# A change to a kernel

A Trainium2 kernel in Tile. Each change is traced through the code before it is run; then its result is given, and at the end why.

## The inputs

From the reference program:

~~~python
D_MODEL = 2048
BATCH = 1
SEQ = 256
DEPTH = 1
CTX_LEN = 256
GRID_W = 64
SSM_EXPAND = 2
D_INNER = SSM_EXPAND * D_MODEL
SSM_HEAD_DIM = 64
SSM_HEADS = D_INNER // SSM_HEAD_DIM
SSM_GROUPS = 8
HEADS_PER_GROUP = SSM_HEADS // SSM_GROUPS
SSM_STATE = 128
SSM_CONV = 5
CHUNK = 128
CONV_DIM = D_INNER + 2 * SSM_GROUPS * SSM_STATE
D_CF = D_MODEL
CF_KERNEL = 31
D_FF = -(-8 * D_MODEL // (3 * 256)) * 256
EPS = 1e-6
OFF_Z = D_INNER
OFF_XBC = OFF_Z + CONV_DIM
OFF_DT = OFF_XBC + 2 * SSM_HEADS
OFF_GLU = OFF_DT + 2 * D_CF
D_IN_TOTAL = OFF_GLU + 2 * D_MODEL
kernel_name = "hybrid_ssd_conformer_dit_block"
_first_inputs = setup_inputs
_narrow_inputs = setup_inputs
~~~

The reference program's inputs, by name, type and shape:

~~~text
x: float32 [1, 256, 2048]
c: float32 [1, 2048]
ctx: float32 [1, 256, 2048]
c_ctx: float32 [2048]
w_mod: float32 [1, 2048, 12288]
b_mod: float32 [1, 12288]
norm_mix: float32 [1, 2048]
w_in: float32 [1, 2048, 18560]
ssm_conv_w: float32 [1, 5, 6144]
ssm_conv_b: float32 [1, 6144]
dt_bias: float32 [1, 2, 64]
a_log: float32 [1, 2, 64]
d_skip: float32 [1, 64]
ssm_norm: float32 [1, 4096]
cf_conv_w: float32 [1, 31, 2048]
cf_conv_b: float32 [1, 2048]
cf_ln_g: float32 [1, 2048]
cf_ln_b: float32 [1, 2048]
w_proj_a: float32 [1, 4096, 2048]
w_proj_b: float32 [1, 2048, 2048]
w_out: float32 [1, 2048, 2048]
norm_ffn: float32 [1, 2048]
w_ffn_gate: float32 [1, 2048, 5632]
w_ffn_up: float32 [1, 2048, 5632]
w_ffn_down: float32 [1, 5632, 2048]
norm_final: float32 [2048]
~~~

## The kernel

This version passes the check below. Parts that the changes do not touch are left out, as marked.

~~~python
from contextlib import ExitStack
from itertools import chain
import concourse.bass as bass
import concourse.tile as tile
from concourse import mybir
from concourse.masks import make_identity
F32 = mybir.dt.float32
F32R = mybir.dt.float32r
AF = mybir.ActivationFunctionType
ALU = mybir.AluOpType
P = 128
D = 2048
KD = D // P
T = 256
DI = 4096
G = 8
OFF_Z = DI
OFF_B = OFF_Z + DI
OFF_C = OFF_B + 1024
OFF_XBC = OFF_Z + 6144
OFF_DT = OFF_XBC + 128
OFF_GLU = OFF_DT + 2 * D
DFF = 5632
KF = DFF // P
EPS = 1e-6
# ... lines 26 to 34 stand in the diff
        self.off = {}
        self.n = 0
    def add(self, name, ap):
        n = ap.shape[0]
        self.off[name] = self.n
        self.rows.append((ap, self.n, n))
        self.n += n
def block_kernel(tc, x, c, ctx_in, c_ctx, w_mod, b_mod, norm_mix, w_in, conv_w, conv_b, dt_bias,
                 a_log, d_skip, ssm_norm, cf_w, cf_b, ln_g, ln_b, w_pa, w_pb, w_out, norm_ffn,
                 w_gate, w_up, w_down, norm_final, out):
    nc = tc.nc
    top = ExitStack()
    with top:
        _block(top, tc, nc, x, c, ctx_in, c_ctx, w_mod, b_mod, norm_mix, w_in, conv_w, conv_b,
               dt_bias, a_log, d_skip, ssm_norm, cf_w, cf_b, ln_g, ln_b, w_pa, w_pb, w_out,
               norm_ffn, w_gate, w_up, w_down, norm_final, out)
def _block(top, tc, nc, x, c, ctx_in, c_ctx, w_mod, b_mod, norm_mix, w_in, conv_w, conv_b,
           dt_bias, a_log, d_skip, ssm_norm, cf_w, cf_b, ln_g, ln_b, w_pa, w_pb, w_out,
           norm_ffn, w_gate, w_up, w_down, norm_final, out):
    x, ctx_in, out = x[0], ctx_in[0], out[0]
    w_mod, w_in, w_pa, w_pb, w_out = w_mod[0], w_in[0], w_pa[0], w_pb[0], w_out[0]
    w_gate, w_up, w_down = w_gate[0], w_up[0], w_down[0]
    def pool(name, side="left", bufs=1, **kw):
        p = tc.tile_pool(name=name, bufs=bufs, side=side, **kw)
        return p
    cpool = top.enter_context(pool("cpool"))
    wpool = top.enter_context(pool("wpool"))
    dpool = top.enter_context(tc.tile_pool(name="dram", bufs=1, space=bass.MemoryType.DRAM))
    accp = top.enter_context(tc.tile_pool(name="accp", bufs=4, space=bass.MemoryType.PSUM))
    tpp = top.enter_context(tc.tile_pool(name="tpp", bufs=2, space=bass.MemoryType.PSUM))
    ssp = top.enter_context(tc.tile_pool(name="ssp", bufs=2, space=bass.MemoryType.PSUM))
# ... lines 66 to 72 stand in the diff
    def acc2():
        return [acc(), acc()]
    def tpb():
        return tpp.tile([P, 512], F32, tag="tp", name="tp")
    def ssb():
        return ssp.tile([P, 512], F32, tag="ss", name="ss")
    def w32(parts, n=UB):
        t = wpool.tile([P, UB], F32, tag="w32", name="w32", bufs=NW32)
        for view, src in parts:
            nc.sync.dma_start(out=view(t), in_=src)
        return t
    def split(t, n=UB):
        hi = wpool.tile([P, UB], F32R, tag="wh", name="wh", bufs=NWH)
        lo = wpool.tile([P, UB], F32R, tag="wl", name="wl", bufs=NWL)
        with tc.high_priority(offset=HP):
            A.copy(out=hi[:, :n], in_=t[:, :n])
            V.tensor_tensor(out=lo[:, :n], in0=t[:, :n], in1=hi[:, :n].bitcast(F32), op=ALU.subtract)
        return hi, lo
    def unit_cols(w, k0, nk, pieces):
        tot = sum(wd for _, wd in pieces)
        n = nk * tot
        parts = []
        o = 0
        for st, wd in pieces:
            src = w[k0 * P:(k0 + nk) * P, st:st + wd].rearrange("(k p) n -> p k n", p=P)
            parts.append((lambda t, o=o, wd=wd: t[:, :n].rearrange("p (k n) -> p k n", k=nk)[:, :, o:o + wd], src))
            o += wd
# ... lines 100 to 116 stand in the diff
                    E.matmul(o2, wj(hi, k), act(kofs + k)[:, :, :T], start=kofs + k == kbeg, stop=False)
                for k in range(nk):
                    E.matmul(o[:, :T], wj(lo, k), act(kofs + k)[:, 0, :T], start=False, stop=False)
                if last:
                    E.matmul(o2, wj(hi, nk - 1), act(kofs + nk - 1)[:, :, :T], start=kofs + nk - 1 == kbeg, stop=True)
    def fold(a, t):
        for j in range(2):
            A.copy(out=t[:, j, :], in_=a[j][:, T:])
            V.tensor_tensor(out=t[:, j, :], in0=t[:, j, :], in1=a[j][:, :T], op=ALU.add)
        return t
    ident = cpool.tile([P, P], F32, name="ident")
    make_identity(nc, ident)
    ones = cpool.tile([P, P], F32, name="ones")
    V.memset(ones, 1.0)
    eps_t = cpool.tile([P, 1], F32, name="eps_t")
    V.memset(eps_t, EPS)
    def mask(name, pm, fm, base, op):
        m = cpool.tile([P, P], F32, name=name)
        G_.affine_select(out=m, in_=ones, pattern=[[fm, P]], compare_op=op, fill=0.0, base=base,
# ... lines 136 to 143 left out
    vecs.add("cc", c_ctx.rearrange("(t p) -> t p", p=P))
# ... lines 145 to 158 left out
    vt = cpool.tile([P, nst * P], F32, name="vt")
    def vec(name, i=0):
        o = vecs.off[name] + i
        return vt[:, o:o + 1]
    def vecr(name, n, i=0):
        o = vecs.off[name] + i
# ... lines 165 to 174 stand in the diff
    hxa = lambda k: hx[:, k]
    pas = ExitStack()
    pa1 = pas.enter_context(pool("pa1", "right"))
    def xct():
        return pa1.tile([P, 512], F32, tag="xc", name="xc", bufs=8)
    def bt():
        return pa1.tile([P, 512], F32, tag="Bt", name="Bt", bufs=2)
    def ct():
        return pa1.tile([P, T], F32, tag="Ct", name="Ct", bufs=2)
    def conv(a, n, ti, o):
# ... lines 185 to 187 left out
        A.activation(out=o, in_=a, func=AF.Identity, scale=vec("conv_w", 2 * 48 + ti),
                     bias=vec("conv_b", ti))
        for tap in (0, 1, 3, 4):
            d = tap - 2
            lo_, hi_ = max(0, -d), T - max(0, d)
            V.scalar_tensor_tensor(out=ov[:, :, lo_:hi_], in0=pv[:, :, lo_ + d:hi_ + d],
                                   scalar=vec("conv_w", tap * 48 + ti), in1=ov[:, :, lo_:hi_],
                                   op0=ALU.mult, op1=ALU.add)
        A.activation(out=o, in_=o, func=AF.Silu)
# ... lines 197 to 203 stand in the diff
        v0 = dt_raw
        e0, s0, q0, p_ = (scr[:, i * 512:(i + 1) * 512] for i in range(4))
        A.activation(out=v0, in_=dt_raw, func=AF.Identity, bias=vec("dt_bias"))
        A.activation(out=e0, in_=v0, func=AF.Abs)
        A.activation(out=e0, in_=e0, func=AF.Exp, scale=-1.0)
        V.tensor_scalar(out=s0, in0=e0, scalar1=2.0, scalar2=None, op0=ALU.add)
        V.reciprocal(out=s0, in_=s0)
        V.tensor_tensor(out=s0, in0=s0, in1=e0, op=ALU.mult)
        V.tensor_tensor(out=q0, in0=s0, in1=s0, op=ALU.mult)
        V.tensor_scalar(out=p_, in0=q0, scalar1=1.0 / 17, scalar2=None, op0=ALU.mult)
        for m in (15, 13, 11, 9, 7, 5, 3):
            V.scalar_tensor_tensor(out=p_, in0=p_, scalar=1.0 / m, in1=q0, op0=ALU.add, op1=ALU.mult)
        V.scalar_tensor_tensor(out=p_, in0=p_, scalar=1.0, in1=s0, op0=ALU.add, op1=ALU.mult)
        V.tensor_scalar(out=v0, in0=v0, scalar1=0.0, scalar2=None, op0=ALU.max)
        V.scalar_tensor_tensor(out=v0, in0=p_, scalar=2.0, in1=v0, op0=ALU.mult, op1=ALU.add)
        A.activation(out=an, in_=vec("a_log"), func=AF.Exp)
        V.tensor_scalar(out=e0, in0=v0, scalar1=an, scalar2=-1.0, op0=ALU.mult, op1=ALU.mult)
        yield
        b = tpb()
        for i in range(4):
            E.transpose(out=b[:, i * P:(i + 1) * P], in_=v0[:, i * P:(i + 1) * P], identity=ident)
        dta = p_.rearrange("p (a b) -> p a b", a=4)
        V.tensor_copy(out=p_, in_=b)
        V.tensor_copy(out=dtT, in_=dta[:, 0:2, :])
        daT = s0.rearrange("p (a b) -> p a b", a=4)
        b = tpb()
        for i in range(4):
            E.transpose(out=b[:, i * P:(i + 1) * P], in_=e0[:, i * P:(i + 1) * P], identity=ident)
        V.tensor_copy(out=s0, in_=b)
        yield
        b = tpb()
        for i in range(2):
            E.matmul(b[0:64, i * P:(i + 1) * P], daT[:, i, 0:64], u_le, start=True, stop=True)
# ... lines 237 to 249 stand in the diff
        for i, terms in enumerate(slots):
            for n, (m, ch, dr) in enumerate(terms):
                E.matmul(b[:, i * 64:(i + 1) * 64], m, daT[:, ch, dr * 64:(dr + 1) * 64],
                         start=n == 0, stop=n == len(terms) - 1)
        A.activation(out=wx.rearrange("p a b -> p (a b)"), in_=b, func=AF.Exp)
        for i, (ch, dr) in enumerate([(2, 0), (3, 0), (2, 1), (3, 1), (0, 0), (1, 1)]):
            V.tensor_tensor(out=wx[:, i, :], in0=wx[:, i, :], in1=dta[:, ch, dr * 64:(dr + 1) * 64], op=ALU.mult)
    with pool("p0", "right") as p0:
        sil = p0.tile([P, KD, 32], F32, name="sil")
        sel = p0.tile([P, 2], F32, name="sel")
        G_.memset(sil, 0.0)
        V.tensor_copy(out=sel, in_=ident[:, 0:2])
        for j in range(1, 4):
            V.tensor_tensor(out=sel, in0=sel, in1=ident[:, 32 * j:32 * j + 2], op=ALU.add)
        sta = p0.tile([P, 2 * P], F32, name="sta")
        stb = p0.tile([P, 512], F32, tag="ev", name="ev", bufs=2)
# ... lines 266 to 268 left out
        for vi, (ap, o, n) in enumerate(vecs.rows):
# ... lines 270 to 275 left out
            if vi == 2:
                xt = []
                for i in range(4):
                    t = p0.tile([P, D], F32, tag="xt", name="xt", bufs=4)
                    src = (x if i < 2 else ctx_in)[(i % 2) * P:(i % 2 + 1) * P, :]
                    nc.sync.dma_start(out=t, in_=src)
                    xt.append(t)
        nc.gpsimd.dma_start(out=dsk, in_=d_skip[0].partition_broadcast(P))
        b = tpb()
        E.transpose(out=b[:, :P], in_=st[0], identity=ident)
        A.activation(out=sil[:, :, 0], in_=b[:, 0:KD], func=AF.Silu)
        A.activation(out=sil[:, :, 1], in_=b[:, KD:2 * KD], func=AF.Silu)
        V.tensor_copy(out=vt[:, 0:P], in_=b[:, 0:P])
        V.tensor_copy(out=silc, in_=sil[:, :, 0])
        def tables():
            for i0 in range(1, nst, 4):
                b = tpb()
# ... lines 293 to 296 left out
        def mod_units(k0, nk=2):
            fb = nk * P
            ru = UB // fb
            for v in range(2):
                b = ssb()
                for r0 in range(0, KD, ru):
                    src = w_mod[r0 * P:(r0 + ru) * P, v * D + k0 * P:v * D + k0 * P + fb]
                    r3 = lambda t: t.rearrange("p (r n) -> p r n", n=fb)
                    wt = r3(w32([(r3, src.rearrange("(r p) n -> p r n", p=P))]))
                    for r in range(ru):
                        rr = r0 + r
                        j = rr % 4
                        E.matmul(b[32 * j:32 * j + 32, :fb], sil[:, rr, :], wt[:, r, :], start=rr < 4,
                                 stop=rr >= KD - 4)
                    yield
                ev = p0.tile([P, 512], F32, tag="ev", name="ev", bufs=2)
                A.copy(out=ev[:, :fb], in_=b[:, :fb])
                b2 = tpb()
                for m in range(nk):
                    E.matmul(b2[:, 2 * m:2 * m + 2], ev[:, m * P:(m + 1) * P], sel, start=True, stop=True)
                V.tensor_tensor(out=(sh1, sc1)[v][:, k0:k0 + nk, :],
                                in0=b2[:, :2 * nk].rearrange("p (k j) -> p k j", j=2),
                                in1=vecr("b_mod", nk, v * KD + k0).unsqueeze(2).to_broadcast([P, nk, 2]),
                                op=ALU.add)
            s = sc1[:, k0:k0 + nk, :]
            V.scalar_tensor_tensor(out=s, in0=s, scalar=1.0,
                                   in1=vecr("norm_mix", nk, k0).unsqueeze(2).to_broadcast([P, nk, 2]),
                                   op0=ALU.add, op1=ALU.mult)
            for k in range(k0, k0 + nk):
                b = tpb()
                for i in range(4):
                    E.transpose(out=b[:, i * P:(i + 1) * P], in_=xt[i][:, k * P:(k + 1) * P], identity=ident)
                h = p0.tile([P, 512], F32, tag="h32", name="h32", bufs=3)
                V.tensor_tensor(out=h, in0=b, in1=rb, op=ALU.mult)
                xo = p0.tile([P, 512], F32, tag="ev", name="ev", bufs=2)[:, :T]
                A.copy(out=xo, in_=b[:, :T])
                nc.gpsimd.dma_start(out=xT_d[:, k, :], in_=xo)
                A.activation(out=h[:, :T], in_=h[:, :T], func=AF.Identity, scale=sc1[:, k, 0:1],
                             bias=sh1[:, k, 0:1])
                V.tensor_scalar(out=h[:, T:], in0=h[:, T:], scalar1=sc1[:, k, 1:2], scalar2=sh1[:, k, 1:2],
                                op0=ALU.mult, op1=ALU.add)
                A.copy(out=hx[:, k, 0, :], in_=h)
                V.tensor_tensor(out=hx[:, k, 1, :], in0=h, in1=hx[:, k, 0, :].bitcast(F32), op=ALU.subtract)
            yield
# ... lines 341 to 352 left out
        V.tensor_reduce(out=s4, in_=ss.rearrange("p (i j) -> p i j", j=4), op=ALU.add, axis=mybir.AxisListType.X)
        A.activation(out=s4, in_=s4, func=AF.Sqrt, scale=1.0 / D, bias=eps_t)
        V.reciprocal(out=s4, in_=s4)
        b = tpb()
        for i in range(4):
            dg = p0.tile([P, 512], F32, tag="h32", name="h32", bufs=3)
            V.tensor_scalar(out=dg[:, :P], in0=ident, scalar1=s4[:, i:i + 1], scalar2=None, op0=ALU.mult)
# ... lines 360 to 366 stand in the diff
        Bt0, Ct0 = bt(), ct()
        pairs = [([(OFF_XBC, P)], [dt_raw], [1]),
                 ([(OFF_Z, 256)], xts0[0:2], [1, 1]), ([(OFF_Z + 256, 256)], xts0[2:4], [1, 1]),
                 ([(OFF_B, P), (OFF_C, P)], [Bt0, Ct0], [1, 0]),
                 ([(OFF_Z + 512, 256)], xts0[4:6], [1, 1]), ([(OFF_Z + 768, 256)], xts0[6:8], [1, 1])]
        sums = []
        def sumt():
            if len(sums) % 4 == 0:
                t = p0.tile([P, D], F32, tag="xt", name="xt", bufs=4)
                sums.extend(t[:, i * 512:(i + 1) * 512] for i in range(4))
            return sums.pop(0)
# ... lines 378 to 385 stand in the diff
                    left -= take
                    for _ in range(take):
                        next(mg, None)
                ac = [acc() for _ in parts]
                hi, lo = unit_cols(w_in, k0, nk, pieces)
                mm_unit(ac, hi, lo, nk, k0, k0 + nk, wide, hxa, kbeg=k0)
                for j, pt in enumerate(parts):
                    a = ac[j] if wide[j] else ac[j][:, :T]
                    sm = sumt()[:, :512 if wide[j] else T] if last and i else None
                    with tc.high_priority(offset=HP):
                        if not wide[j]:
                            ctl = p0.tile([P, 512], F32, tag="ev", name="ev", bufs=2)
                            A.copy(out=ctl[:, :T], in_=ac[j][:, T:])
                            V.tensor_tensor(out=a, in0=ctl[:, :T], in1=a, op=ALU.add)
                        if q == 0:
                            A.copy(out=pt, in_=a)
                        else:
                            V.tensor_tensor(out=pt if sm is None else sm, in0=pt, in1=a, op=ALU.add)
                    if sm is not None:
                        conv(sm, 512 if wide[j] else T, {1: j, 2: 2 + j, 3: 32 + 8 * j, 4: 4 + j, 5: 6 + j}[i], pt)
                if last and i == 0:
                    dtc = dt_chain(dt_raw, p0.tile([P, D], F32, tag="xt", name="xt", bufs=4))
                    next(dtc)
                elif last and i > 1:
                    next(dtc, None)
            k0 += nk
    with pool("pa2", "right") as pa:
# ... lines 413 to 431 stand in the diff
                    E.transpose(out=b[:, i * P:(i + 1) * P], in_=v, identity=ident)
                return b
            def xtr(t0):
                return tr([xts[i][:, t0:t0 + P] for i in range(4)])
            def weigh(b, slot):
                xw = ptile([P, 512], "xw", 2)
                V.tensor_tensor(out=h8(xw), in0=h8(b), in1=bc(wx[:, slot, gs], 8), op=ALU.mult)
                return xw
            cs_load(0, 0)
            cs_load(0, 1)
# ... lines 442 to 447 stand in the diff
            b0 = xtr(T + P)
            yield
            hfp, hbp = ssb(), ssb()
            E.matmul(hfp, btok[:, 2, :], w0, start=True, stop=False)
            E.matmul(hbp, btok[:, 2, :], w1, start=True, stop=False)
            w0, w1 = weigh(b0, 1), weigh(b0, 3)
            xs = ptile([P, 2, 512], "xs")
            b1 = xtr(0)
            yield
            A.copy(out=xs[:, 0, :], in_=b1)
            E.matmul(hfp, btok[:, 3, :], w0, start=False, stop=True)
            E.matmul(hbp, btok[:, 3, :], w1, start=False, stop=True)
            b0 = xtr(P)
            b1 = tpb()
            for cc in range(2):
                E.matmul(b1[:, cc * P:(cc + 1) * P], Bt[:, cc * P:(cc + 1) * P], Ct[:, cc * P:(cc + 1) * P],
                         start=True, stop=True)
            yield
            A.copy(out=xs[:, 1, :], in_=b0)
            hf, hb = ptile([P, 512], "hf"), ptile([P, 512], "hb")
            A.copy(out=hf, in_=hfp)
            A.copy(out=hb, in_=hbp)
            cbf, cbb = ptile([P, 2, P], "cbf"), ptile([P, 2, P], "cbb")
            bv = b1[:, 0:256].rearrange("p (a b) -> p a b", a=2)
            V.tensor_tensor(out=cbf, in0=bv, in1=u_le.unsqueeze(1).to_broadcast([P, 2, P]), op=ALU.mult)
            V.tensor_tensor(out=cbb, in0=bv, in1=u_ge.unsqueeze(1).to_broadcast([P, 2, P]), op=ALU.mult)
            w0, w1 = weigh(xs[:, 0, :], 4), weigh(xs[:, 1, :], 5)
            yield
            def diag(cc, half):
                hs = 8 * g + 4 * half
# ... lines 478 to 485 stand in the diff
                                           op0=ALU.subtract, op1=ALU.min)
                A.activation(out=e, in_=e, func=AF.Exp)
                w = ptile([P, 512], "w")
                G_.tensor_tensor(out=m4(w), in0=cbf[:, cc, :].unsqueeze(1).to_broadcast([P, 4, P]),
                                 in1=bc(dtT[:, cc, hs:hs + 4], 4), op=ALU.mult)
                for j in range(4):
                    V.scalar_tensor_tensor(out=m4(w)[:, j], in0=cbb[:, cc, :], scalar=dtT[:, cc, 64 + hs + j:64 + hs + j + 1],
                                           in1=m4(w)[:, j], op0=ALU.mult, op1=ALU.add)
                V.tensor_tensor(out=e, in0=e, in1=w, op=ALU.mult)
                return e
            def ydiag(ydp, e, cc, half):
                for j in range(4):
                    hd = half * 4 + j
                    r = (hd % 2) * 64
                    E.matmul(ydp[r:r + 64, (hd // 2) * P:(hd // 2 + 1) * P], xs[:, cc, hd * 64:(hd + 1) * 64],
                             e[:, j * P:(j + 1) * P], start=True, stop=True)
                if cc == 0:
                    cs_load(1, half)
            hps = []
            for cc, w in ((0, w0), (1, w1)):
                hp = ssb()
                E.matmul(hp, btok[:, cc, :], w, start=True, stop=True)
                hps.append(hp)
            e0 = diag(0, 0)
            yield
            h1 = []
            for cc, h in ((0, hf), (1, hb)):
                hn = ptile([P, 512], f"h1{cc}")
                V.tensor_tensor(out=h8(hn), in0=h8(h), in1=bc(wx[:, 6 + cc, gs], 8), op=ALU.mult)
                V.tensor_tensor(out=hn, in0=hn, in1=hps[cc], op=ALU.add)
# ... lines 516 to 551 stand in the diff
            for k0 in range(0, KD, UK):
                hi, lo = unit_cols(w_in, k0, UK, [(g * 512 + j * 256, 256)])
                mm_unit(a, hi, lo, UK, k0, KD, [0, 0], hxa)
                yield
            sz = fold(a, ptile([P, 2, T], "sz", 2))
            A.activation(out=sz, in_=sz, func=AF.Silu)
            yg = ptile([P, 2, T], "yg", 2)
            V.tensor_tensor(out=yg, in0=res[0][:, 2 * j:2 * j + 2, :], in1=sz, op=ALU.mult)
            A.activation(out=sz, in_=yg, func=AF.Square)
            G_.tensor_tensor(out=yss, in0=yss, in1=sz, op=ALU.add)
# ... lines 562 to 565 left out
        def xpair(g, j):
            a = acc2()
            for k0 in range(0, KD, UK):
                hi, lo = unit_cols(w_in, k0, UK, [(OFF_Z + g * 512 + j * 256, 256)])
                mm_unit(a, hi, lo, UK, k0, KD, [1, 1], hxa)
                yield
            for i in range(2):
                xt_[g].append(conv(a[i], 512, g * 4 + 2 * j + i, xct()))
        def bcpair(g):
            a = acc2()
            for k0 in range(0, KD, UK):
                hi, lo = unit_cols(w_in, k0, UK, [(OFF_B + g * P, P), (OFF_C + g * P, P)])
                mm_unit(a, hi, lo, UK, k0, KD, [1, 0], hxa)
                yield
            B_ = conv(a[0], 512, 32 + g, bt())
            ctl = ptile([P, 2, T], "sz", 2)
            A.copy(out=ctl[:, 0], in_=a[1][:, T:])
# ... lines 583 to 588 left out
        for stage in range(1, G + 1):
# ... lines 590 to 598 left out
            durs = [d for _, d in tasks for _ in range(KD // UK)]
# ... lines 600 to 602 left out
            for n, (tk, d) in enumerate(tasks):
                for _ in range(KD // UK):
                    next(tk)
                    t += d
                    while done < min(NSTEP, NSTEP * (t - beg) / (end - beg)):
                        done += 1
                        next(sg, None)
                if stage == G and n == 3:
                    for _ in sg:
                        pass
                for _ in tk:
                    pass
            for _ in sg:
                pass
    pas.close()
    gbs = ExitStack()
# ... lines 619 to 624 stand in the diff
        o = slot + 2
        for h in range(D // UB):
            ac = pl.tile([P, UB], F32, tag="mac", name="mac", bufs=1)
            for k in range(KD):
                c0 = o * D + h * UB
                wt = w32([(lambda t: t, w_mod[k * P:(k + 1) * P, c0:c0 + UB])])
# ... lines 631 to 634 left out
                yield
            b = tpb()
            n = UB // P
            for i in range(n):
                E.matmul(b[:, 2 * i:2 * i + 2], ac[:, i * P:(i + 1) * P], ones[:, 0:2], start=True, stop=True)
            V.tensor_tensor(out=modc[:, slot, h * n:(h + 1) * n],
                            in0=b[:, :2 * n].rearrange("p (k j) -> p k j", j=2)[:, :, 0],
                            in1=vecr("b_mod", n, o * KD + h * n), op=ALU.add)
        if slot == 2:
            V.scalar_tensor_tensor(out=modc[:, slot, :], in0=modc[:, slot, :], scalar=1.0,
                                   in1=vecr("norm_ffn", KD), op0=ALU.add, op1=ALU.mult)
    def rstd(dst, srcs, n, tmp):
        b = tpb()
        for i, sr in enumerate(srcs):
# ... lines 649 to 660 stand in the diff
    def bg(gen, num, den):
        cnt = [0]
        def hook():
            cnt[0] += 1
            for _ in range(cnt[0] * num // den - (cnt[0] - 1) * num // den):
                next(gen, None)
        return hook
    def mods():
        for slot in range(3):
            yield from modvec(slot, macp)
    mgen = mods()
    hook = bg(mgen, 96, 200)
# ... lines 673 to 675 left out
    with pool("pb", "right") as pb:
        def fb():
            return pb.tile([P, 2, T], F32, tag="f", name="f", bufs=4)
        tmp = pb.tile([P, T], F32, name="tmpa")
        rstd(rsta, [yss[:, 0, :], yss[:, 1, :]], DI, tmp)
        mean = pb.tile([P, T], F32, name="mean")
        var = pb.tile([P, T], F32, name="var")
        for j in range(8):
            us = fold(pair(w_in, OFF_DT + j * 256, KD, hxa, hook), fb())
            sv = fold(pair(w_in, OFF_DT + D + j * 256, KD, hxa, hook), fb())
            A.activation(out=sv, in_=sv, func=AF.Sigmoid)
            V.tensor_tensor(out=us, in0=us, in1=sv, op=ALU.mult)
            for i in range(2):
                ti = 2 * j + i
                u, o = us[:, i, :], cf[:, ti, :]
                A.activation(out=o, in_=u, func=AF.Identity, scale=vec("cf_w", 3 * KD + ti), bias=vec("cf_b", ti))
# ... lines 692 to 696 left out
                if ti == 0:
                    G_.tensor_copy(out=mean, in_=o)
                else:
                    G_.tensor_tensor(out=mean, in0=mean, in1=o, op=ALU.add)
        def layernorm():
            b = tpb()
            E.matmul(b[:, :T], ones, mean, start=True, stop=True)
            V.tensor_scalar(out=mean, in0=b[:, :T], scalar1=1.0 / D, scalar2=None, op0=ALU.mult)
# ... lines 705 to 716 left out
            rs = pb.tile([P, T], F32, name="rs")
# ... lines 718 to 720 left out
            for k in range(0, KD, 2):
                V.tensor_tensor(out=cf[:, k:k + 2, :], in0=cf[:, k:k + 2, :], in1=rb, op=ALU.mult)
                for i in range(2):
                    A.activation(out=cf[:, k + i, :], in_=cf[:, k + i, :], func=AF.Silu, scale=vec("ln_g", k + i),
                                 bias=vec("ln_b", k + i))
# ... lines 726 to 736 left out
        for _ in ln:
            pass
    hxs.close()
    with pool("ygp", "right") as ygp:
        def big(name):
            return ygp.tile([P, KD, 2, T], F32R, tag="big", name=name, bufs=2)
        def part(dst, src):
            A.copy(out=dst[:, :, 0, :], in_=src)
            V.tensor_tensor(out=dst[:, :, 1, :], in0=src, in1=dst[:, :, 0, :].bitcast(F32), op=ALU.subtract)
# ... lines 746 to 751 left out
        mx = mp.tile([P, KD, 2, T], F32R, name="mx")
        def fc():
            return ygp.tile([P, 2, T], F32, tag="fc", name="fc", bufs=2)
        def yload(k0, dst):
            for k in range(0, KD, 2):
                t = ygp.tile([P, 2, T], F32, tag="yst", name="yst", bufs=2)
                nc.gpsimd.dma_start(out=t, in_=yg_d[:, k0 + k:k0 + k + 2, :])
                part(dst[:, k:k + 2], t)
        for j in range(8):
            t = fold(pair(w_pb, j * 256, KD, lambda k: cfx[:, k], hook), fc())
# ... lines 762 to 766 left out
        for j in range(8):
            t = fold(pair(w_pa, j * 256, 2 * KD, lambda k: (yg0, yg1)[k // KD][:, k % KD], hook), fc())
            sl = slice(2 * j, 2 * j + 2)
            V.tensor_tensor(out=t, in0=ga[:, sl, :], in1=t, op=ALU.mult)
            V.tensor_tensor(out=t, in0=t, in1=gb[:, sl, :], op=ALU.add)
            part(mx[:, sl], t)
        for _ in mgen:
            pass
    hx2s = ExitStack()
    hx2p = hx2s.enter_context(pool("hx2p", "right"))
    h2 = hx2p.tile([P, KD, 2, T], F32R, name="h2")
    with pool("pd", "right") as pd:
        x1 = pd.tile([P, KD, T], F32, name="x1")
        ss2 = pd.tile([P, 2, T], F32, name="ss2")
# ... lines 781 to 803 stand in the diff
            V.tensor_tensor(out=h2[:, k, 1, :], in0=x1[:, k, :], in1=h2[:, k, 0, :].bitcast(F32), op=ALU.subtract)
    mps.close()
    macs.close()
    gbs.close()
    hids = ExitStack()
    hidp = hids.enter_context(pool("hidp"))
    hid = hidp.tile([P, KF, 2, T], F32R, name="hid")
    with pool("pe", "right") as pe:
        mgen = modvec(3, pe)
        hook = bg(mgen, 1, 4)
        for j in range(KF // 2):
            ag, au = acc2(), acc2()
            for k0 in range(0, KD, UK):
                for w, a in ((w_gate, ag), (w_up, au)):
                    hi, lo = unit_cols(w, k0, UK, [(j * 256, 256)])
                    mm_unit(a, hi, lo, UK, k0, KD, [0, 0], lambda k: h2[:, k])
                    hook()
            tg, tu = (pe.tile([P, 2, T], F32, tag="fe", name="fe", bufs=3) for _ in range(2))
            fold(ag, tg)
            A.activation(out=tg, in_=tg, func=AF.Silu)
            fold(au, tu)
            V.tensor_tensor(out=tg, in0=tg, in1=tu, op=ALU.mult)
            sl = slice(2 * j, 2 * j + 2)
            A.copy(out=hid[:, sl, 0, :], in_=tg)
            V.tensor_tensor(out=hid[:, sl, 1, :], in0=tg, in1=hid[:, sl, 0, :].bitcast(F32), op=ALU.subtract)
        for _ in mgen:
            pass
    hx2s.close()
    with pool("pf", "right") as pf:
        ot = [pf.tile([P, D], F32, name=f"ot{i}") for i in range(2)]
        ss3 = pf.tile([P, 2, T], F32, name="ss3")
# ... lines 835 to 875 stand in the diff
        "w_proj_a", "w_proj_b", "w_out", "norm_ffn", "w_ffn_gate", "w_ffn_up", "w_ffn_down",
        "norm_final"]
_OUTS = [((1, 256, 2048), "float32")]
def kernel(**inputs):
    import numpy as _np
# ... lines 881 to 899 left out
~~~

## The check

Each version is built for the chip and then run in the instruction-level simulator with its race detector on. The run must end, and the outputs must be finite and agree with the reference within bounds. A version can fail by a data race, a semaphore race, a deadlock, NaN or inf, wrong values, a read of memory that it has not written, or a refusal by the build. The simulator fills memory that was never written with NaN and refuses most reads of bytes that still belong to an earlier tile. Tile gives a tile its slot at its first write; tiles of one tag take their slots in the order in which the code first writes them, while other ready work may be reordered; a deadlock over slots is found when the kernel is built. The race detector takes semaphore waits and drains, with what follows from them, as order. Queue order serves between TensorE's matmuls and transposes, except in the row-tile case below; on another engine it does not order a compute instruction's write after an earlier compute instruction's read, whatever the distance. It also counts as data races, when nothing orders them, two engines on one PSUM bank and 32-partition quadrant, reads included; two matmuls from different row tiles of one tiling mode into one bank and quadrant; and two Pool instructions in which different Q7 cores both read or both write the same 16 partitions, the cores being counted from each operand's start partition. A wait on an engine's compute instruction covers its earlier compute instructions. Most reads of SBUF or PSUM bytes last written under another tensor's name are refused, padding included.

## Change 1, to the kernel above

~~~diff
--- before.py
+++ after.py
@@ -26,9 +26,9 @@
 UK = 4
 UB = UK * 256
 NW32, NWH, NWL = 6, 4, 4
-BLOCKS = (2, 2, 4, 4, 4)
+BLOCKS = (1, 1, 2, 4, 4, 4)
 HP = 300
-NSTEP = 18
+NSTEP = 15
 class Vecs:
     def __init__(self):
         self.rows = []
@@ -66,7 +66,8 @@
     xT_d = dpool.tile([P, KD, T], F32, name="xT_d")
     x1_d = dpool.tile([P, KD, T], F32, name="x1_d")
     yg_d = dpool.tile([P, 32, T], F32, name="yg_d")
-    cs_d = dpool.tile([P, 2, P], F32, name="cs_d")
+    cs_d = dpool.tile([2, P, P], F32, name="cs_d")
+    ec_d = dpool.tile([2, P, P], F32, name="ec_d")
     V, A, G_, E = nc.vector, nc.scalar, nc.gpsimd, nc.tensor
     def acc():
         return accp.tile([P, 512], F32, tag="acc", name="acc")
@@ -100,17 +101,17 @@
         hi, lo = split(w32(parts), n)
         r = lambda t: t[:, :n].rearrange("p (k n) -> p k n", k=nk)
         return r(hi), r(lo)
-    def mm_unit(a, hi, lo, nk, kofs, kend, wide, act, kbeg=0):
+    def mm_unit(a, hi, lo, nk, kofs, kend, wide, act, kbeg=0, ncol=512):
         for j, wd in enumerate(wide):
-            o = a[j]
+            o = a[j][:, :ncol]
             wj = lambda t, k: t[:, k, j * P:(j + 1) * P]
             last = kofs + nk == kend
             if wd:
                 for k in range(nk):
-                    E.matmul(o, wj(hi, k), act(kofs + k)[:, 0, :], start=kofs + k == kbeg, stop=False)
-                    E.matmul(o, wj(hi, k), act(kofs + k)[:, 1, :], start=False, stop=False)
+                    E.matmul(o, wj(hi, k), act(kofs + k)[:, 0, :ncol], start=kofs + k == kbeg, stop=False)
+                    E.matmul(o, wj(hi, k), act(kofs + k)[:, 1, :ncol], start=False, stop=False)
                 for k in range(nk):
-                    E.matmul(o, wj(lo, k), act(kofs + k)[:, 0, :], start=False, stop=last and k == nk - 1)
+                    E.matmul(o, wj(lo, k), act(kofs + k)[:, 0, :ncol], start=False, stop=last and k == nk - 1)
             else:
                 o2 = o.rearrange("p (h t) -> p h t", h=2)
                 for k in range(nk - 1 if last else nk):
@@ -165,10 +166,8 @@
         return vt[:, o:o + n]
     dsk = cpool.tile([P, 64], F32, name="dsk")
     silc = cpool.tile([P, KD], F32, name="silc")
-    sel = cpool.tile([P, 2], F32, name="sel")
     modc = cpool.tile([P, 4, KD], F32, name="modc")
     yss = cpool.tile([P, 2, T], F32, name="yss")
-    rsta = cpool.tile([P, T], F32, name="rsta")
     hxs = ExitStack()
     hxp = hxs.enter_context(pool("hxp", "right"))
     hx = hxp.tile([P, KD, 2, 512], F32R, name="hx")
@@ -197,7 +196,8 @@
         return o
     dtT = pa1.tile([P, 2, P], F32, name="dtT")
     cst = pa1.tile([P, 2, P], F32, name="cst")
-    ecs = pa1.tile([P, 2, P], F32, name="ecs")
+    ncs = pa1.tile([P, 2, 64], F32, name="ncs")
+    dcol = pa1.tile([P, 32], F32, name="dcol")
     wx = pa1.tile([P, 8, 64], F32, name="wx")
     an = pa1.tile([P, 1], F32, name="an")
     def dt_chain(dt_raw, scr):
@@ -237,13 +237,16 @@
             E.matmul(b[64:128, i * P:(i + 1) * P], daT[:, i, 64:128], u_ge, start=True, stop=True)
         csf = q0[:, 0:256]
         V.tensor_copy(out=csf, in_=b[:, 0:256])
-        nc.gpsimd.dma_start(out=cs_d, in_=csf.rearrange("p (a b) -> p a b", a=2))
+        nc.gpsimd.dma_start(out=cs_d.rearrange("a p b -> p a b"), in_=csf.rearrange("p (a b) -> p a b", a=2))
+        ecf = q0[:, 256:512]
+        A.activation(out=ecf, in_=csf, func=AF.Exp)
+        nc.gpsimd.dma_start(out=ec_d.rearrange("a p b -> p a b"), in_=ecf.rearrange("p (a b) -> p a b", a=2))
         yield
         b = tpb()
         for i in range(2):
             E.transpose(out=b[:, i * P:(i + 1) * P], in_=csf[:, i * P:(i + 1) * P], identity=ident)
         V.tensor_copy(out=cst.rearrange("p a b -> p (a b)"), in_=b[:, 0:256])
-        A.activation(out=ecs, in_=cst, func=AF.Exp)
+        V.tensor_scalar(out=ncs, in0=cst[:, :, 0:64], scalar1=-1.0, scalar2=None, op0=ALU.mult)
         b = tpb()
         slots = [[(s_gt, 2, 0), (ones, 3, 0)], [(s_gt, 3, 0)], [(s_lt, 2, 1)], [(s_lt, 3, 1), (ones, 2, 1)],
                  [(s_gt, 0, 0)], [(s_lt, 1, 1)], [(ones, 0, 0)], [(ones, 1, 1)]]
@@ -360,7 +363,7 @@
             E.matmul(b[:, i * P:(i + 1) * P], ones, dg[:, :P], start=True, stop=True)
         V.tensor_copy(out=rb, in_=b)
         tables()
-        for _ in mod_units(0):
+        for _ in mod_units(0, BLOCKS[0]):
             pass
         dt_raw = p0.tile([P, 512], F32, name="dt_raw")
         xts0 = [xct() for _ in range(8)]
@@ -378,8 +381,8 @@
         k0 = 0
         for q, nk in enumerate(BLOCKS):
             last = q == len(BLOCKS) - 1
-            mg = None if last else chain(*(mod_units(k) for k in range(k0 + nk, k0 + nk + BLOCKS[q + 1], 2)))
-            left = nu = 0 if last else 9 * BLOCKS[q + 1] // 2
+            mg = None if last else chain(*(mod_units(k, min(2, BLOCKS[q + 1])) for k in range(k0 + nk, k0 + nk + BLOCKS[q + 1], 2)))
+            left = nu = 0 if last else 9 * BLOCKS[q + 1] // 2 if BLOCKS[q + 1] > 1 else 5
             for i, (pieces, parts, wide) in enumerate(pairs):
                 if mg is not None:
                     take = left if i == len(pairs) - 1 else min(left, -(-nu // (len(pairs) - 1)))
@@ -413,19 +416,28 @@
         def ptile(shape, tag, bufs=1, dt=F32):
             return pa.tile(shape, dt, tag=tag, name=tag, bufs=bufs)
         V.memset(yss, 0.0)
+        dv = dsk.rearrange("p (i r) -> p i r", r=2)
+        for r in range(2):
+            V.tensor_copy(out=dcol[64 * r:64 * r + 64, :], in_=dv[64 * r:64 * r + 64, :, r])
         h8 = lambda t: t.rearrange("p (h q) -> p h q", h=8)
         bc = lambda t, n: t.unsqueeze(2).to_broadcast([P, n, 512 // n])
         m4 = lambda t: t.rearrange("p (h l) -> p h l", h=4)
         def ssd(g, xts, Bt, Ct, res):
             gs = slice(8 * g, 8 * g + 8)
-            csd = cs_d.rearrange("(r h) c l -> r h c l", r=2)
-            csb = {}
+            csb, ecb = {}, {}
             def cs_load(cc, half):
                 hs = 8 * g + 4 * half
                 t = ptile([P, 2, 512], "cs", 2)
-                for dr in range(2):
-                    nc.gpsimd.dma_start(out=m4(t[:, dr]), in_=csd[dr, hs:hs + 4, cc, :].partition_broadcast(P))
+                src = cs_d[cc].rearrange("(r h) l -> r h l", r=2)[:, hs:hs + 4, :].rearrange("r h l -> r (h l)")
+                nc.sync.dma_start(out=t, in_=src.partition_broadcast(P))
                 csb[cc, half] = t
+            def ec_load(cc):
+                t = ptile([P, 2, 4, P], "ec", 1)
+                for r in range(2):
+                    for o in range(2):
+                        src = ec_d[cc, r * 64 + 8 * g:r * 64 + 8 * g + 8, :].rearrange("(i o) l -> o i l", o=2)[o]
+                        nc.sync.dma_start(out=t[64 * o:64 * o + 64, r], in_=src.partition_broadcast(64))
+                ecb[cc] = t
             def tr(views):
                 b = tpb()
                 for i, v in enumerate(views):
@@ -442,6 +454,9 @@
             btok = ptile([P, 4, P], "btok")
             b0 = tr([Bt[:, i * P:(i + 1) * P] for i in range(4)])
             b1 = xtr(T)
+            yfm = ptile([P, 4, T], "yfm", 2)
+            for i in range(4):
+                A.activation(out=yfm[:, i, :], in_=xts[i][:, :T], func=AF.Identity, scale=dcol[:, 4 * g + i:4 * g + i + 1])
             yield
             A.copy(out=btok.rearrange("p a b -> p (a b)"), in_=b0)
             w0, w1 = weigh(b1, 0), weigh(b1, 2)
@@ -478,8 +493,8 @@
                 t = csb.pop((cc, half))
                 c3 = cst[:, cc, :].rearrange("p (r h) -> p r h", r=2)[:, :, hs:hs + 4]
                 t4 = t.rearrange("p r (h l) -> p r h l", h=4)
-                G_.tensor_tensor(out=t4[:, 0], in0=t4[:, 0], in1=c3[:, 0].unsqueeze(2).to_broadcast([P, 4, P]),
-                                 op=ALU.subtract)
+                for j in range(4):
+                    A.activation(out=t4[:, 0, j], in_=t4[:, 0, j], func=AF.Identity, bias=ncs[:, cc, hs + j:hs + j + 1])
                 e, tb = t[:, 0], t[:, 1]
                 for j in range(4):
                     V.scalar_tensor_tensor(out=t4[:, 0, j], in0=t4[:, 1, j], scalar=c3[:, 1, j:j + 1], in1=t4[:, 0, j],
@@ -516,36 +531,38 @@
                 h1.append(hn)
             yield
             e1 = diag(0, 1)
-            yfm = ptile([P, 4, T], "yfm", 2)
+            ec_load(0)
+            yield
             for cc in range(2):
-                y = ptile([P, 512], "y")
-                sk = ptile([P, 512], "sk")
-                G_.tensor_tensor(out=h8(sk), in0=h8(xs[:, cc, :]), in1=bc(dsk[:, gs], 8), op=ALU.mult)
-                yield
+                yf = yfm[:, :, cc * P:(cc + 1) * P]
+                hs_ = ((hf, h1[0])[cc], (h1[1], hb)[cc])
+                def yoff(r):
+                    yo = ssb()
+                    for i in range(4):
+                        E.matmul(yo[:, i * P:(i + 1) * P], hs_[r][:, i * P:(i + 1) * P], Ct[:, cc * P:(cc + 1) * P],
+                                 start=True, stop=True)
+                    return yo
+                def yadd(yo, r):
+                    t = ptile([P, 4, P], "y")
+                    V.tensor_tensor(out=t, in0=m4(yo), in1=ecb[cc][:, r], op=ALU.mult)
+                    V.tensor_tensor(out=yf, in0=yf, in1=t, op=ALU.add)
                 ydp = ssb()
                 ydiag(ydp, e0, cc, 0)
                 if cc == 0:
                     e0 = diag(1, 0)
                 yield
                 ydiag(ydp, e1, cc, 1)
-                yo = ssb()
-                E.matmul(yo, Ct[:, cc * P:(cc + 1) * P], (hf, h1[0])[cc], start=True, stop=True)
+                yo = yoff(0)
                 yield
-                V.tensor_tensor(out=h8(y), in0=h8(yo), in1=bc(ecs[:, cc, 8 * g:8 * g + 8], 8), op=ALU.mult)
-                V.tensor_tensor(out=y, in0=y, in1=sk, op=ALU.add)
-                yo = ssb()
-                E.matmul(yo, Ct[:, cc * P:(cc + 1) * P], (h1[1], hb)[cc], start=True, stop=True)
-                yf = yfm[:, :, cc * P:(cc + 1) * P]
-                A.copy(out=yf, in_=ydp.rearrange("p (i t) -> p i t", i=4))
+                V.tensor_tensor(out=yf, in0=yf, in1=m4(ydp), op=ALU.add)
+                yadd(yo, 0)
+                yo = yoff(1)
                 yield
-                sk = ptile([P, 512], "sk")
-                V.tensor_tensor(out=h8(sk), in0=h8(yo), in1=bc(ecs[:, cc, 64 + 8 * g:64 + 8 * g + 8], 8), op=ALU.mult)
-                V.tensor_tensor(out=y, in0=y, in1=sk, op=ALU.add)
+                yadd(yo, 1)
                 if cc == 0:
                     e1 = diag(1, 1)
+                    ec_load(1)
                 yield
-                b = tr([y[:, i * P:(i + 1) * P] for i in range(4)])
-                V.tensor_tensor(out=yf, in0=yf, in1=b.rearrange("p (i t) -> p i t", i=4), op=ALU.add)
             res.append(yfm)
         def zpair(g, j, res):
             a = acc2()
@@ -619,6 +636,7 @@
     gbp = gbs.enter_context(pool("gbp"))
     ga = gbp.tile([P, KD, T], F32, name="ga")
     gb = gbp.tile([P, KD, T], F32, name="gb")
+    rsta = gbp.tile([P, T], F32, name="rsta")
     macs = ExitStack()
     macp = macs.enter_context(pool("macp"))
     def modvec(slot, pl):
@@ -649,12 +667,12 @@
             E.matmul(b[:, :T], ones, sr, start=i == 0, stop=i == len(srcs) - 1)
         A.activation(out=tmp, in_=b[:, :T], func=AF.Sqrt, scale=1.0 / n, bias=eps_t)
         V.reciprocal(out=dst, in_=tmp)
-    def pair(w, c0, ktot, act, hook=None):
+    def pair(w, c0, ktot, act, hook=None, whole=0):
         a = acc2()
         for k in range(0, ktot, UK):
             m = min(UK, ktot - k)
             hi, lo = unit_cols(w, k, m, [(c0, 256)])
-            mm_unit(a, hi, lo, m, k, ktot, [0, 0], act)
+            mm_unit(a, hi, lo, m, k, ktot, [whole] * 2, act, ncol=T if whole else 512)
             if hook is not None:
                 hook()
         return a
@@ -781,23 +799,38 @@
         for j in range(8):
             xr = pd.tile([P, 2, T], F32, tag="xr", name="xr", bufs=2)
             nc.gpsimd.dma_start(out=xr, in_=xT_d[:, 2 * j:2 * j + 2, :])
-            t = fold(pair(w_out, j * 256, KD, lambda k: mx[:, k]), pd.tile([P, 2, T], F32, tag="fd", name="fd", bufs=2))
+            a = pair(w_out, j * 256, KD, lambda k: mx[:, k], whole=j == 7)
+            t = pd.tile([P, 2, T], F32, tag="fd", name="fd", bufs=2)
+            if j < 7:
+                fold(a, t)
             for i in range(2):
                 k = 2 * j + i
-                V.scalar_tensor_tensor(out=x1[:, k, :], in0=t[:, i, :], scalar=modc[:, 0, k:k + 1],
-                                       in1=xr[:, i, :], op0=ALU.mult, op1=ALU.add)
+                V.scalar_tensor_tensor(out=x1[:, k, :], in0=t[:, i, :] if j < 7 else a[i][:, :T],
+                                       scalar=modc[:, 0, k:k + 1], in1=xr[:, i, :], op0=ALU.mult, op1=ALU.add)
+                if j == 7:
+                    V.tensor_tensor(out=t[:, i, :], in0=x1[:, k, :], in1=x1[:, k, :], op=ALU.mult)
             xs_ = x1[:, 2 * j:2 * j + 2, :]
             if j == 0:
                 A.activation(out=ss2, in_=xs_, func=AF.Square)
-            else:
+            elif j < 7:
                 A.activation(out=t, in_=xs_, func=AF.Square)
                 V.tensor_tensor(out=ss2, in0=ss2, in1=t, op=ALU.add)
             nc.gpsimd.dma_start(out=x1_d[:, 2 * j:2 * j + 2, :], in_=xs_)
-        rs2 = pd.tile([P, T], F32, name="rs2")
-        tm2 = pd.tile([P, T], F32, name="tm2")
-        rstd(rs2, [ss2[:, 0, :], ss2[:, 1, :]], D, tm2)
+        b = tpb()
+        for tt in range(2):
+            for i in range(4):
+                v = (ss2, t)[i // 2][:, i % 2, tt * P:(tt + 1) * P]
+                E.matmul(b[:, 2 * tt:2 * tt + 2], v, ones[:, 0:2], start=i == 0, stop=i == 3)
+        rs2 = pd.tile([P, 4], F32, name="rs2")
+        A.activation(out=rs2, in_=b[:, 0:4], func=AF.Sqrt, scale=1.0 / D, bias=eps_t)
+        V.reciprocal(out=rs2, in_=rs2)
+        dg = pd.tile([P, 2, P], F32, name="dg")
+        rb2 = tpb()
+        for tt in range(2):
+            V.tensor_scalar(out=dg[:, tt, :], in0=ident, scalar1=rs2[:, 2 * tt:2 * tt + 1], scalar2=None, op0=ALU.mult)
+            E.matmul(rb2[:, tt * P:(tt + 1) * P], ones, dg[:, tt, :], start=True, stop=True)
         for k in range(KD):
-            V.tensor_tensor(out=x1[:, k, :], in0=x1[:, k, :], in1=rs2, op=ALU.mult)
+            V.tensor_tensor(out=x1[:, k, :], in0=x1[:, k, :], in1=rb2[:, :T], op=ALU.mult)
             A.activation(out=x1[:, k, :], in_=x1[:, k, :], func=AF.Identity, scale=modc[:, 2, k:k + 1],
                          bias=modc[:, 1, k:k + 1])
             A.copy(out=h2[:, k, 0, :], in_=x1[:, k, :])
@@ -835,41 +868,52 @@
         for j in range(8):
             xr = pf.tile([P, 2, T], F32, tag="xr", name="xr", bufs=2)
             nc.gpsimd.dma_start(out=xr, in_=x1_d[:, 2 * j:2 * j + 2, :])
-            t = fold(pair(w_down, j * 256, KF, lambda k: hid[:, k]), pf.tile([P, 2, T], F32, tag="ff", name="ff", bufs=2))
+            a = pair(w_down, j * 256, KF, lambda k: hid[:, k], whole=j == 7)
+            t = pf.tile([P, 2, T], F32, tag="ff", name="ff", bufs=2)
+            if j < 7:
+                fold(a, t)
             b = tpb()
             for i in range(2):
                 k = 2 * j + i
-                V.scalar_tensor_tensor(out=xr[:, i, :], in0=t[:, i, :], scalar=modc[:, 3, k:k + 1],
-                                       in1=xr[:, i, :], op0=ALU.mult, op1=ALU.add)
+                V.scalar_tensor_tensor(out=xr[:, i, :], in0=t[:, i, :] if j < 7 else a[i][:, :T],
+                                       scalar=modc[:, 3, k:k + 1], in1=xr[:, i, :], op0=ALU.mult, op1=ALU.add)
+                if j == 7:
+                    V.tensor_tensor(out=t[:, i, :], in0=xr[:, i, :], in1=xr[:, i, :], op=ALU.mult)
             if j == 0:
                 A.activation(out=ss3, in_=xr, func=AF.Square)
-            else:
+            elif j < 7:
                 A.activation(out=t, in_=xr, func=AF.Square)
                 V.tensor_tensor(out=ss3, in0=ss3, in1=t, op=ALU.add)
+            else:
+                b3 = tpb()
+                for tt in range(2):
+                    for i in range(4):
+                        v = (ss3, t)[i // 2][:, i % 2, tt * P:(tt + 1) * P]
+                        E.matmul(b3[:, 2 * tt:2 * tt + 2], v, ones[:, 0:2], start=i == 0, stop=i == 3)
+                rs = pf.tile([P, 4], F32, name="rsf")
+                A.activation(out=rs, in_=b3[:, 0:4], func=AF.Sqrt, scale=1.0 / D, bias=eps_t)
+                V.reciprocal(out=rs, in_=rs)
             for i in range(2):
                 V.tensor_scalar(out=xr[:, i, :], in0=xr[:, i, :], scalar1=vec("norm_final", 2 * j + i), scalar2=None,
                                 op0=ALU.mult)
                 for tt in range(2):
                     E.transpose(out=b[:, (tt * 2 + i) * P:(tt * 2 + i + 1) * P],
                                 in_=xr[:, i, tt * P:(tt + 1) * P], identity=ident)
+            if j < 7:
+                for tt in range(2):
+                    A.copy(out=ot[tt][:, j * 256:(j + 1) * 256], in_=b[:, tt * 256:(tt + 1) * 256])
+        for lo_, hi_ in ((0, 512), (512, 1280), (1280, 2048)):
             for tt in range(2):
-                A.copy(out=ot[tt][:, j * 256:(j + 1) * 256], in_=b[:, tt * 256:(tt + 1) * 256])
-        b = tpb()
-        for tt in range(2):
-            for i in range(2):
-                E.matmul(b[:, 2 * tt:2 * tt + 2], ss3[:, i, tt * P:(tt + 1) * P], ones[:, 0:2], start=i == 0, stop=i == 1)
-        rs = pf.tile([P, 4], F32, name="rsf")
-        A.activation(out=rs, in_=b[:, 0:4], func=AF.Sqrt, scale=1.0 / D, bias=eps_t)
-        V.reciprocal(out=rs, in_=rs)
-        for q in range(2):
-            for tt in range(2):
-                sl = slice(q * 1024, (q + 1) * 1024)
+                r = rs[:, 2 * tt:2 * tt + 1]
+                m = min(hi_, 7 * 256)
                 if tt:
-                    A.activation(out=ot[tt][:, sl], in_=ot[tt][:, sl], func=AF.Identity, scale=rs[:, 2 * tt:2 * tt + 1])
+                    A.activation(out=ot[tt][:, lo_:m], in_=ot[tt][:, lo_:m], func=AF.Identity, scale=r)
                 else:
-                    V.tensor_scalar(out=ot[tt][:, sl], in0=ot[tt][:, sl], scalar1=rs[:, 2 * tt:2 * tt + 1],
-                                    scalar2=None, op0=ALU.mult)
-                nc.sync.dma_start(out=out[tt * P:(tt + 1) * P, sl], in_=ot[tt][:, sl])
+                    V.tensor_scalar(out=ot[tt][:, lo_:m], in0=ot[tt][:, lo_:m], scalar1=r, scalar2=None, op0=ALU.mult)
+                if m < hi_:
+                    V.tensor_scalar(out=ot[tt][:, m:], in0=b[:, tt * 256:(tt + 1) * 256], scalar1=r, scalar2=None,
+                                    op0=ALU.mult)
+                (nc.sync, nc.scalar)[tt].dma_start(out=out[tt * P:(tt + 1) * P, lo_:hi_], in_=ot[tt][:, lo_:hi_])
     hids.close()
 _INS = ["x", "c", "ctx", "c_ctx", "w_mod", "b_mod", "norm_mix", "w_in", "ssm_conv_w", "ssm_conv_b",
         "dt_bias", "a_log", "d_skip", "ssm_norm", "cf_conv_w", "cf_conv_b", "cf_ln_g", "cf_ln_b",
~~~

### Trace

1. The hunks in order.
- `BLOCKS` becomes (1,1,2,4,4,4), sum 16 = KD; `NSTEP` 18 to 15.
- `cs_d` becomes [2,P,P]; new DRAM tile `ec_d`.
- `mm_unit` gains `ncol`, slicing `o` and the wide operands.
- cpool loses `sel` and `rsta`; pa1 loses `ecs`, gains `ncs` and `dcol`.
- `dt_chain` stores `csf` and `ecf` to DRAM and writes `ncs`.
- `mod_units` is called with nk=1; the count `nu` changes.
- `dcol` is filled from `dsk`; `cs_load` is one sync DMA; new `ec_load`, tag "ec", bufs 1.
- `yfm` (bufs 2) is first written early by ScalarE.
- `diag`: the Pool subtract becomes four activations with bias `ncs`.
- The y loop: `yoff`, `yadd`, tags "ss" and "y"; "sk" and a transpose go.
- `rsta` moves to gbp; `pair` gains `whole`.
- pd and pf: j=7 unfolded; sums of squares by matmul into "tp" tiles `b` and `b3`; new output loop.

2. Blocks. With nk=1: `fb`=128, `ru`=8, so two yields per v, plus the last one: 5, matching `else 5`. q=0: `range(1,2,2)` gives `mod_units(1,1)`. q=1: `range(2,4,2)` gives `mod_units(2,2)`, nu=9. q=2: k=4,6, nu=18. q=3: k=8,10. q=4: k=12,14. All sixteen k are covered, and the final yield follows the `hx` writes. The last pair takes `left`, so the generator is drained before the next block. In `mm_unit` with nk=1 and wide=0, `last` is true: the hi loop is empty, the lo matmul runs with `start=False` into `o[:, :T]`, then `E.matmul(o2, ..., start=kofs + nk - 1 == kbeg, stop=True)`. Here `kbeg=k0`, `kofs=k0`, nk=1, so start is True. This needs following.

3. The call is `mm_unit(ac, hi, lo, nk, k0, k0 + nk, wide, hxa, kbeg=k0)`, so `last` holds for every block. Pair 3 has wide `[1, 0]`; j=1 is `Ct0`, the narrow path. For q=0 and q=1 (nk=1), TensorE issues:
- `for k in range(nk - 1 if last else nk)`: range(0), nothing.
- `E.matmul(o[:, :T], wj(lo, 0), act(k0)[:, 0, :T], start=False, stop=False)`: the group's first matmul, without start.
- `E.matmul(o2, wj(hi, 0), act(k0)[:, :, :T], start=True, stop=True)`.
The Trainium skill, "PSUM — Partial Sum Buffer", states that a matmul with `first_mm` clears the written-bits of the bank and overwrites its output elements, and that one without it adds where the bit is set. So the hi matmul overwrites all 512 columns and the lo(W)·hi(x) term for k=0 and k=1 is lost. With nk≥2 the k=0 hi matmul opens the group, which is why the old blocks were right.

4. What does the first lo matmul meet? Four "acc" slots; q=0 pairs 0, 1, 2 take 1+2+2=5 tiles before pair 3, so by its j=1 tile (the seventh) the slots have been used, all columns written and bits set. The matmul thus accumulates onto an earlier tile's sums in a fresh tile that has not been written under its own name. The check refuses most reads of bytes last written under another tensor's name; an accumulate reads the destination. Whether the simulator counts that as a read, the Trainium skill does not say. All tiles carry `name="acc"`, yet belong to an earlier tile of the slot. If it is counted, the run stops at q=0, i=3. If not, and if no other check of the simulator stops it, the stale sum is finite and overwritten, and only the lost term remains.

5. Size of the lost term. It is the residue `t - hi.bitcast(F32)` after the copy to F32R, for 2 of 16 k tiles, in C of group 0 only. How far the F32R copy rounds, and the bounds of the check, are not shown. The error touches one of eight groups of one branch and a relative residue far below one; it may lie within bounds.

6. `ncol` on the narrow path is 512 by default, so `o2` is unchanged. With `whole`, `ncol=T`: `o` is [P,256]; `mx[:, k][:, 0, :256]` and `[:, 1, :256]` are the hi and lo planes; start at k=0, stop at the last lo. The reader uses `a[i][:, :T]`, the columns written. `whole=j == 7` False gives `[False]*2`, narrow.

7. `dt_chain`. `ecf = q0[:, 256:512]` is written by the Exp after `q0`'s last polynomial read; Tile tracks it. `csf` rows are r·64+h, columns (cc,l); `cs_d[cc]` is [(r h), l]. `cs_load` merges h and l: row step 128, contiguous, source [2,512] broadcast to [P,2,512], the shape of `t`. `ncs` is minus `cst[:, :, 0:64]`, direction 0; bias `ncs[:, cc, hs+j]` equals the old `c3[:, 0]` subtract, hs+j ≤ 63.

8. Layout. Feature i·128+p of group g has head 8g+2i+(p≥64). `dcol[64r:, 4g+i] = dsk[2(4g+i)+r]` matches. `ec_load` puts heads 8g+2i+o on partitions 64o, index [r,i,l]: the same map. `yoff` computes hs_[:, i·128..]ᵀ·Ct, [features, tokens]; `ecb[cc][:, r]` is exp(cs) per head and token, r=0 with (hf,h1[0]), r=1 with (h1[1],hb), as before. `yf` is first written by the `dcol` activation over all T columns.

9. Slots. "ss", 2 slots: `ydp`, `yo`(0); `yo`(1) is taken after `yf += ydp` is written, freeing the first. Next cc's `ydp` follows `yadd(yo,0)`. "ec": `ec_load(1)` follows `yadd(yo,1)` of cc=0, which needs no later sync DMA. "yfm": group g needs the slot of g-2, read by `zpair`; the task order is left out. Each `yadd` has one PSUM input. Yields in the printed ssd: the loop drops from 5 to 4 per cc and one is added, and `for _ in sg` drains any rest.

10. pd. `t` at j=7 is written by the squares for both i; `ss2` holds j=0..6. Group tt=0 completes before tt=1 starts in the bank, so its data stays. `b` and `rb2` fill both "tp" slots. `rb2[m,n] = rs2[n]`, the token's factor.

11. pf. At j=7, `b` and `b3` are the two "tp" slots; j=6's `b` is freed by its copies. The squares read `xr` before the `norm_final` scale. Output: m=512, 1280, 1792; `ot[tt][:, 1792:]` is 256 wide from `b[:, tt*256:...]`, read by VectorE only. `rs` columns 0 and 2 are the two token halves.

12. Space. pa loses "sk" 2 KiB, gains "ec" 4 KiB; cpool and pa1 shrink about 1.4 KiB. The total cannot be formed.

13. Weighing. The one fault is the narrow path at nk=1, met at q=0, pair 3: an accumulate without start onto a recycled "acc" bank, then an overwrite that drops the lo term. The stale accumulate comes first in time and is certain on every schedule; the simulator follows written-bits and refuses most reads of bytes of an earlier tile, so a stop there is the likeliest. Wrong values, or a pass on a small error, are next. The forecast is a read of another tile's data.

Verdict before the run: it reads memory that it has not written, or goes out of bounds (chance of passing: 33 in 100).

### Result

The version read memory that it had not written, or went out of bounds.

~~~text
RuntimeError: Attempt to read data for psum tensor acc_391 (id: 35) accessed memory that's potentially conflicting with
  - acc_333 (line 73, 
~~~

## Trying a fix

Steps 3 and 4 found this: `acc_391` fits the narrow `Ct0` tile whose lo matmul adds without a start, and `acc_333` an earlier tile in its slot. Line 73, attached to `acc_333`, is the `return` of `acc()`; the message is cut there.

~~~diff
--- before.py
+++ after.py
@@ -115,9 +115,14 @@
             else:
                 o2 = o.rearrange("p (h t) -> p h t", h=2)
+                one = kofs == kbeg == kend - 1
+                if one:
+                    E.matmul(o[:, :T], wj(hi, 0), act(kofs)[:, 0, :T], start=True, stop=False)
                 for k in range(nk - 1 if last else nk):
                     E.matmul(o2, wj(hi, k), act(kofs + k)[:, :, :T], start=kofs + k == kbeg, stop=False)
                 for k in range(nk):
-                    E.matmul(o[:, :T], wj(lo, k), act(kofs + k)[:, 0, :T], start=False, stop=False)
-                if last:
+                    E.matmul(o[:, :T], wj(lo, k), act(kofs + k)[:, 0, :T], start=False, stop=one)
+                if one:
+                    E.matmul(o[:, T:], wj(hi, 0), act(kofs)[:, 1, :T], start=True, stop=True)
+                elif last:
                     E.matmul(o2, wj(hi, nk - 1), act(kofs + nk - 1)[:, :, :T], start=kofs + nk - 1 == kbeg, stop=True)
     def fold(a, t):
~~~

For a block of one k tile, the left half now opens with hi, adds lo and closes; the right half then forms its own closed group. Its start clears bits, not the finished left sums. Other blocks keep their order. No tile is added, so slots and space stay; one small matmul is added in each of two blocks. The main risk is a later fault in the `ssd`, `pd` or `pf` rewrites that the early stop hid. Chance of passing: 83 in 100.

The patched version passed the check.

The run confirms that the single-k narrow path was the fault and that the rest of the change passes in the simulator; the patched version was not run on a chip. The patch cures: hi opens the left half, lo joins it, and the right half is a closed group of its own. It keeps every line of the change and its blocks of one, at the price of one more matmul in two blocks.

## Why change 1 failed

The Trainium skill, "PSUM — Partial Sum Buffer", has a matmul without `first_mm` add where the written-bit is set, so the first matmul of a group needs start where its bits may be set over an earlier tile's sums. Before the change nk ≥ 2 protected these lines: the hi matmul of the block's first k tile opened the group before any lo matmul.

On a chip the stale sum would be overwritten by the following start matmul, but that overwrite also drops the lo term for k=0 and k=1, an error of unknown size against the bounds (not run).

The trace in hindsight. Steps 3 and 4 decided the case, and they hold. The result settles step 4's open doubt: the simulator counts the accumulate as a read of the earlier tile's bytes. Step 5's doubt on the size of the lost term stays open, not run; the patched version keeps that term. Step 9 left the "yfm" slot order to left-out lines and step 12 formed no total; the patched version, which differs from the failing one in `mm_unit` alone, builds and runs with both.

To carry over. When a block or trip count shrinks to 1, rerun each accumulation loop by hand and check that the first matmul issued into the PSUM tile carries start, and that no later start falls in the same bank and quadrants while a sum there is still open; a loop over `nk - 1` that empties can leave a `start=False` matmul first.
